# A change to a kernel

A Trainium2 kernel in raw Bass for eight cores. Each change is traced through the code before it is run; then its result is given, and at the end why.

## The inputs

From the reference program:

~~~python
D_MODEL = 1024
BATCH = 8
SEQ = 4096
DEPTH = 1
MEM_TOKENS = 256
RMS_EPS = 1e-5
D_MIX = D_MODEL
HEAD_DIM = 64
ATTN_WIDTH = D_MIX // 2
N_Q_HEADS = ATTN_WIDTH // HEAD_DIM
N_KV_HEADS = 2
Q_PER_KV = N_Q_HEADS // N_KV_HEADS
WINDOW = 128
ATTN_BLOCK = 128
ROT_DIM = HEAD_DIM // 4
ROPE_THETA = 500000.0
MAX_POS_OFFSET = 2048
SSD_WIDTH = D_MIX - ATTN_WIDTH
SSD_HEAD_DIM = 64
SSD_HEADS = SSD_WIDTH // SSD_HEAD_DIM
SSD_GROUPS = 2
SSD_HEADS_PER_GROUP = SSD_HEADS // SSD_GROUPS
SSD_STATE = 128
SSD_CONV = 4
SSD_CHUNK = 128
SSD_CONV_DIM = SSD_WIDTH + 2 * SSD_GROUPS * SSD_STATE
DT_MIN = 0.001
DT_MAX = 0.1
SPLIT_POINTS = (
    ATTN_WIDTH,
    ATTN_WIDTH + N_KV_HEADS * HEAD_DIM,
    ATTN_WIDTH + 2 * N_KV_HEADS * HEAD_DIM,
    ATTN_WIDTH + 2 * N_KV_HEADS * HEAD_DIM + SSD_WIDTH,
    ATTN_WIDTH + 2 * N_KV_HEADS * HEAD_DIM + SSD_WIDTH + SSD_CONV_DIM,
)
IN_PROJ_DIM = SPLIT_POINTS[-1] + SSD_HEADS
XATTN_HEADS = 4
XATTN_HEAD_DIM = 128
N_GROUPS = 4
~~~

The reference program's inputs, by name, type and shape, before any split over the cores:

~~~text
x: float32 [8, 4096, 1024]
mem: float32 [8, 256, 1024]
positions: int32 [8, 4096]
mix_norm_w: float32 [1, 1024]
w_in: float32 [1, 1024, 2312]
attn_sinks: float32 [1, 8]
ssd_conv_w: float32 [1, 4, 1024]
ssd_conv_b: float32 [1, 1024]
ssd_dt_bias: float32 [1, 8]
ssd_a_log: float32 [1, 8]
ssd_d: float32 [1, 8]
attn_out_norm_w: float32 [1, 512]
ssd_out_norm_w: float32 [1, 512]
w_out: float32 [1, 1024, 1024]
xattn_norm_w: float32 [1, 1024]
mem_norm_w: float32 [1, 1024]
xattn_w_q: float32 [1, 1024, 512]
xattn_w_kv: float32 [1, 1024, 1024]
xattn_w_o: float32 [1, 512, 1024]
ffn_norm_w: float32 [1, 1024]
router_group_w: float32 [1, 1024, 4]
router_group_b: float32 [1, 4]
router_expert_w: float32 [1, 1024, 32]
router_expert_b: float32 [1, 32]
expert_w_gate: float32 [1, 32, 1024, 256]
expert_w_up: float32 [1, 32, 1024, 256]
expert_w_down: float32 [1, 32, 256, 1024]
final_norm_w: float32 [1024]
~~~

## The kernel

This version passes the check below. Parts that the changes do not touch are left out, as marked.

~~~python
import numpy as np
import concourse.bass as bass
import concourse.mybir as mybir
from concourse.bass_utils import run_bass_kernel_spmd
F32 = mybir.dt.float32
BF16 = mybir.dt.bfloat16
I32 = mybir.dt.int32
AF = mybir.ActivationFunctionType
ALU = mybir.AluOpType
PI = float(np.pi)
D = 1024
# ... lines 12 to 19 stand in the diff
OOB = 1 << 20
CASTP = 8.0
EPSC = 32.0 * float(np.sqrt(1e-5))
NXG, NXT = 4, 2
I_E, I_EM, I_G, I_GM, I_OFF, I_TOK2, I_TRI, I_TOK, I_K, NIOT = 0, 32, 64, 68, 72, 104, 136, 264, 296, 328
class Sched:
    def __init__(self, nc):
# ... lines 27 to 32 left out
            self.sem[e] = nc.alloc_semaphore("s_" + e)
# ... lines 34 to 41 left out
        self.efree = {e: 0.0 for e in self.eng}
        self.kready = {}
# ... lines 44 to 50 stand in the diff
        for b in writes:
            t = max(t, self.kread_t.get(b, 0.0) + lat)
# ... lines 53 to 60 left out
    def _need(self, e, ev):
# ... lines 62 to 67 left out
        for k2, v2 in self.vc.get((k, v), {}).items():
            if self.waited[e].get(k2, 0) < v2:
                self.waited[e][k2] = v2
# ... lines 71 to 90 left out
    def op(self, e, fn, reads=(), writes=(), cost=0.5):
        self._model(e, reads, writes, cost)
        self.defer = {}
        self._deps(e, reads, writes)
        waits = list(self.defer.values())
        self.defer = None
        for (s_, v_) in waits[:-1]:
            self.eng[e].wait_ge(s_, v_)
        ins = fn(self.eng[e])
        first = ins
        if isinstance(ins, tuple):
            first, ins = ins
        if waits:
            first._wait_ge(*waits[-1])
        self.cnt[e] += 1
        ins.then_inc(self.sem[e], 1)
        vc_ = dict(self.waited[e])
        vc_[e] = max(vc_.get(e, 0), self.cnt[e] - 1)
        self.vc[(e, self.cnt[e])] = vc_
        self._record((e, self.cnt[e]), reads, writes)
    def dma(self, q, out, in_, key, reads=(), writes=(), **kw):
        nb = 1
        for d_ in out.shape:
            nb *= int(d_)
        nb *= 2 if out.dtype == BF16 else 4
        self._model(q, reads, writes, 2.0 + nb / 150e3, dma=True, occ=(nb / 175e3 if q == "pool" else 0.1))
        dk = ("d", key)
        if dk not in self.dsem:
            self.dsem[dk] = self.nc.alloc_semaphore("d_%d" % len(self.dsem))
            self.dcnt[dk] = 0
        self._deps(q, reads, writes)
        ins = self.eng[q].dma_start(out=out, in_=in_, **kw)
        self.dcnt[dk] += 16
        ins.then_inc(self.dsem[dk], 16)
        self.vc[(dk, self.dcnt[dk])] = dict(self.waited[q])
        self._record((dk, self.dcnt[dk]), reads, writes)
    def idma(self, fn, key, reads=(), writes=()):
        self._model("pool", reads, writes, 4.0, dma=True, occ=1.2)
        dk = ("d", key)
        if dk not in self.dsem:
            self.dsem[dk] = self.nc.alloc_semaphore("d_%d" % len(self.dsem))
# ... lines 132 to 163 left out
    def alloc(self, shape, dtype):
        esz = 2 if dtype == BF16 else 4
        n = int(np.prod(shape))
        nb = (n * esz + 31) // 32 * 32
        assert self.off + nb <= self.cap, ("SBUF arena overflow", self.off, nb, self.cap)
        a = self.t[:, self.off // 4:(self.off + nb) // 4]
        self.off += nb
        if dtype != F32:
            a = a.bitcast(dtype)
        a = a[:, 0:n]
        if len(shape) == 2:
            a = a.rearrange("p (a b) -> p a b", a=shape[0])
        elif len(shape) == 3:
            a = a.rearrange("p (a b c) -> p a b c", a=shape[0], b=shape[1])
        return a
def build(T, stop=99):
# ... lines 180 to 190 left out
def _build(T, chk):
# ... lines 192 to 197 left out
    nc = bass.Bass("TRN2", target_bir_lowering=False)
    def din(name, shape, dt=F32):
# ... lines 200 to 206 stand in the diff
    xq_d = din("xq", [D, 512])
    xkv_d = din("xkv", [D, 1024])
    xo_d = din("xo", [512, D])
# ... lines 210 to 216 left out
    tri_d = din("tri", [128, 128])
    rotm_d = din("rotm", [128, 128])
    out_d = nc.dram_tensor("out", [T, D], F32, kind="ExternalOutput").ap()
# ... lines 220 to 225 stand in the diff
    A = Arena(nc, 207 * 1024)
# ... lines 227 to 237 left out
        for _ in range(8):
# ... lines 239 to 243 left out
    def PSa(n=1):
        while True:
            free = [(ps_i[0] + d) % 8 for d in range(8) if not ps_busy[(ps_i[0] + d) % 8]]
            if len(free) >= n:
                take = free[:n]
                for i in take:
                    ps_busy[i] = True
                ps_i[0] = (take[-1] + 1) % 8
                return [(pst[:, i * 512:(i + 1) * 512], "ps%d" % i) for i in take]
            yield
    def PSr(*keys):
        for k in keys:
            ps_busy[int(k[2:])] = False
    def fsz(ap):
        n = 1
        for d in ap.shape[1:]:
            n *= int(d)
        return n
# ... lines 262 to 273 stand in the diff
        if op1 is None:
            S.op(eng, lambda e: e.tensor_scalar(out=out, in0=in0, scalar1=s1, scalar2=None, op0=op0), R, W,
                 cost=ecost(eng, out))
        else:
            S.op(eng, lambda e: e.tensor_scalar(out=out, in0=in0, scalar1=s1, scalar2=s2, op0=op0, op1=op1), R, W,
                 cost=ecost(eng, out))
    def stt(eng, out, in0, sc, in1, op0, op1, R, W):
        S.op(eng, lambda e: e.scalar_tensor_tensor(out=out, in0=in0, scalar=sc, in1=in1, op0=op0, op1=op1), R, W,
             cost=ecost(eng, out))
    def cp(eng, out, in_, R, W):
        if eng == "act":
            S.op(eng, lambda e: e.activation(out=out, in_=in_, func=AF.Copy), R, W, cost=ecost(eng, out))
        else:
            S.op(eng, lambda e: e.tensor_copy(out=out, in_=in_), R, W, cost=ecost(eng, out))
    def mm(lst, R, W):
        def f(e):
            first = None
            for (o, l, r, st, sp) in lst:
# ... lines 292 to 298 stand in the diff
            first = None
            for (o, i_) in lst:
# ... lines 301 to 306 left out
    def memset(eng, ap, v, W):
        S.op(eng, lambda e: e.memset(ap, v), (), W)
    cols = A.alloc([NCOL], F32)
    off_rows = A.off
    rows = A.alloc([NROW], F32)
    identf = A.alloc([128], F32)
# ... lines 313 to 319 stand in the diff
    jall = A.alloc([1032], F32)
    junk = jall[:, 0:1024]
# ... lines 322 to 326 left out
    S.dma("sp", cols, cols_d, "cols", writes=["cols"])
    S.dma("sp", rows, rows_d, "rows", writes=["rows"])
    S.dma("sp", identf, ident_d, "identf", writes=["identf"])
# ... lines 330 to 336 stand in the diff
    ts("dve", abc, abc, -1.0, None, ALU.mult, None, ["abc"], ["abc"])
    one_c = ones[:, 0:1]
    rotb = A.alloc([128], BF16)
    S.dma("sp", junk[:, 0:128], rotm_d, "junk", writes=["junk"])
    cp("dve", rotb, junk[:, 0:128], ["junk"], ["rotb"])
    slv = sl_d.rearrange("(a p c) o -> a p (c o)", a=3, p=128)
# ... lines 343 to 355 stand in the diff
        act(rstd, rstd, AF.Exp, [krs], [krs], scale=-0.5)
    mark0 = A.off
    Wf = A.alloc([8, 1792], BF16)
# ... lines 359 to 399 stand in the diff
    xc = A.alloc([8, 64], BF16)
# ... lines 401 to 407 stand in the diff
    smA = A.alloc([32], F32)
    memset("dve", halo, 0.0, ["halo%d" % c for c in range(8)])
    memset("dve", Sst, 0.0, ["Sst"])
    memset("dve", Sbf, 0.0, ["Sbf"])
    Wkv = Wo
# ... lines 413 to 419 stand in the diff
        ssc, rsc = sm[:, 10:11], sm[:, 11:12]
        for m in range(2):
            S.dma("sp", memx, mem_d[m * 128:(m + 1) * 128, :], "memx", writes=KMEMX)
# ... lines 423 to 458 left out
    for q_ in range(2):
        memset("dve", Vhs[q_][:, :, :, 64:65], 1.0, ["Vh%d_%d" % (q_, c) for c in range(5)])
        memset("dve", kThs[q_], 0.0, ["kTh%d" % q_])
    def XT(s_):
        return ["xT%d_%d" % (s_ % 2, j) for j in range(4)]
    def run_streams(gens):
        gens = list(gens)
# ... lines 466 to 484 left out
    def rstd_g(ss, rstd, inv_n, kss, krs):
        act(rstd, ss, AF.Ln, [kss, "epsc"], [krs], scale=inv_n, bias=epsc)
# ... lines 487 to 492 stand in the diff
            n = s_ * 4 + j
            kx = "xin%d" % j0
            kss, krs, kxn = "a1ss%d" % j0, "a1rs%d" % j0, "xn%d" % j0
            ssc = smA[:, j0 * 2:j0 * 2 + 1]
# ... lines 497 to 505 stand in the diff
            pbb = pb.bitcast(BF16)
# ... lines 507 to 548 stand in the diff
        qT, kTh = qTs[q_], kThs[q_]
        kqT, kkT = "qT%d" % q_, "kTh%d" % q_
        yield from wait(("trig", s_), ("swa", s_ - 2))
# ... lines 552 to 556 left out
        for (ca, outap, kout) in items:
# ... lines 558 to 569 left out
            tt("pool", outap, rt1, rt2, ALU.add, ["rt1", "rt2"], [kout])
# ... lines 571 to 580 stand in the diff
            xp = xpre[par]
            kxp = "xpre%d" % par
# ... lines 583 to 585 left out
            PSr(ka)
# ... lines 587 to 594 stand in the diff
            for jt in range(1, 4):
# ... lines 596 to 607 stand in the diff
            yield
# ... lines 609 to 633 stand in the diff
        qT, kTh, Vh = qTs[q_], kThs[q_], Vhs[q_]
        kqT, kkT = "qT%d" % q_, "kTh%d" % q_
        yield from wait(("rope", s_), ("a3", s_))
        ssc, rsc = smA[:, 8:9], smA[:, 9:10]
        for j in range(4):
            n = s_ * 4 + j
            tok = slice(j * 128, (j + 1) * 128)
# ... lines 641 to 663 stand in the diff
                    for b in blocks:
                        pi = (i % 2) * 2 + i // 2
                        lst.append((pO[:, i * 65:(i + 1) * 65], Pb[b][:, pi * 128:(pi + 1) * 128], Vh[:, j + b, g, :],
                                    b == blocks[0], b == blocks[-1]))
                mm(lst, ["P0", "P1", "Vh%d_%d" % (q_, j), "Vh%d_%d" % (q_, j + 1)], [kO])
                yield
                pOv = pO[:, 0:260].rearrange("p (i d) -> p i d", i=4)
# ... lines 671 to 674 left out
                tt("dve", attn[:, g * 256:(g + 1) * 256].rearrange("p (i d) -> p i d", i=4), pOv[:, :, 0:64],
# ... lines 676 to 696 stand in the diff
            yield from wait(("ssdT", n - 2))
# ... lines 698 to 740 stand in the diff
               XACT, [kcb])
            yield
            tt("dve", cbm, pcb[:, 0:256].rearrange("p (g l) -> p g l", g=2),
# ... lines 744 to 763 stand in the diff
        XACT = ["xact%d_%d" % (p_, c) for c in range(8)]
        for j in range(4):
            n = s_ * 4 + j
            q_ = n % 2
            yield from wait(("ssdF", n))
# ... lines 769 to 777 stand in the diff
               XACT + ["Sbf"], [kyo])
            yield
            mm([(pst_[:, g * 256:(g + 1) * 256], xsB_[:, 512 + g * 128:512 + (g + 1) * 128],
# ... lines 781 to 817 stand in the diff
        FL[("ssd", s_)] = True
# ... lines 819 to 827 stand in the diff
            tr([(pbb[:, c * 128:(c + 1) * 128], mx_[:, c * 128:(c + 1) * 128]) for c in range(8)], identb,
               ["mixA%d" % (j % 2), "mixB%d" % (j % 2), "identb"], [kb])
# ... lines 830 to 834 left out
            for hf in range(2):
                (po, ko), = yield from PSa(1)
# ... lines 837 to 847 stand in the diff
        for e_ in range(4 * st, 4 * st + 4):
# ... lines 849 to 854 left out
                yield
# ... lines 856 to 871 stand in the diff
        chk(8)
    chk(9)
    A_keys = list(S.last_w.keys())
    A.off = mark0
# ... lines 876 to 886 left out
    smB = A.alloc([32], F32)
# ... lines 888 to 890 left out
    A.off = mark0 + NPRE * 12288
# ... lines 892 to 899 left out
    A.off = markM
# ... lines 901 to 911 left out
    posi = A.alloc([8], I32)
# ... lines 913 to 933 left out
        ssc, rsc = smB[:, par * 2:par * 2 + 1], smB[:, par * 2 + 1:par * 2 + 2]
        kss, krs, kxn = "lass%d" % par, "lars%d" % par, "x2n%d" % par
        for s_ in range(NSTP):
# ... lines 937 to 962 left out
        for s_ in range(NSTP):
# ... lines 964 to 996 left out
        ssc = smB[:, 12 + par:13 + par]
        kss = "xoss%d" % par
        for s_ in range(NSTP):
# ... lines 1000 to 1063 left out
        for s_ in range(NSTP):
# ... lines 1065 to 1162 left out
    for q_ in (-1, -2):
# ... lines 1164 to 1180 left out
    A.off = markM
    S.fence([k for k in S.last_w.keys() if not k.startswith("Wp")])
# ... lines 1183 to 1211 left out
    pc, kc_ = PS()
# ... lines 1213 to 1224 left out
    eid, tst, kk, ge1, ge2, lt32, s12, w_ = col[0:8]
# ... lines 1226 to 1257 left out
    ts("dve", fl, pv[:, 0:96], 8191.5, None, ALU.is_ge, None, [kv_], ["fl"])
    stt("dve", itok, fl, -8192.0, pv[:, 0:96], ALU.mult, ALU.add, ["fl", kv_], ["itok"])
# ... lines 1260 to 1267 stand in the diff
        return nc.values_load(pri[row:row + 1, t:t + 1], engines=[EN[e]], min_val=0, max_val=mx,
# ... lines 1269 to 1315 left out
        pb, kb = bank(t % 2)
        pbb = pb.bitcast(BF16)
# ... lines 1318 to 1320 left out
        pb, kb = bank(t % 2)
# ... lines 1322 to 1326 left out
        pb, kb = bank(2 + t % 2)
# ... lines 1328 to 1335 left out
        pb, kb = bank(2 + t % 2)
# ... lines 1337 to 1339 left out
        pb, kb = bank(4)
        pbb = pb.bitcast(BF16)
# ... lines 1342 to 1348 left out
        for hf in range(2):
# ... lines 1350 to 1358 left out
    def sq(t):
        ss = smB[:, 16 + t % 4:17 + t % 4]
        act(sqo, zb[t % 4][:, 0:1025], AF.Square, ZK(t), ["junk", "fss%d" % (t % 4)], scale=1.0 / 32, accum_out=ss)
# ... lines 1362 to 1368 stand in the diff
        ts("dve", wsel, fnw, fl[:, t:t + 1], omf[:, t:t + 1], ALU.mult, ALU.add, ["fl", "omf", "rows"],
# ... lines 1370 to 1409 left out
def _prep_shared(inp):
# ... lines 1411 to 1426 left out
    kd = [np.concatenate([k[:, g * 64:(g + 1) * 64]] * 2, axis=1) for g in range(2)]
# ... lines 1428 to 1431 left out
        d_ = m_ % 64
# ... lines 1433 to 1436 left out
    def colv(vv):
        return np.asarray(vv, f32).reshape(8, 128).T
    cols = np.zeros((128, NCOL), f32)
# ... lines 1440 to 1444 left out
    cw = np.asarray(inp["ssd_conv_w"], f32)[0]
    for c in range(8):
# ... lines 1447 to 1460 stand in the diff
    rows1[R_ALOG:R_ALOG + 8] = inp["ssd_a_log"][0]
# ... lines 1462 to 1469 stand in the diff
                                              np.asarray(inp["router_expert_w"], f32)[0]], axis=1))
    gu = np.concatenate([np.asarray(inp["expert_w_gate"], f32)[0].reshape(32, 8, 128, 256),
# ... lines 1472 to 1498 left out
def run(inp, T, stop=99):
# ... lines 1500 to 1502 left out
    for b in range(NCORES):
# ... lines 1504 to 1510 stand in the diff
def kernel(**inputs):
    return run(inputs, SEQ)
~~~

## The check

Each version is built for the chip and then run in the instruction-level simulator with its race detector on. The run must end, and the outputs must be finite and agree with the reference within bounds. A version can fail by a data race, a semaphore race, a deadlock, NaN or inf, wrong values, a read of memory that it has not written, or a refusal by the build. The simulator fills memory that was never written with NaN and refuses most reads of bytes that still belong to an earlier tile. The race detector takes semaphore waits and drains, with what follows from them, as order. Queue order serves between TensorE's matmuls and transposes, except in the row-tile case below; on another engine it does not order a compute instruction's write after an earlier compute instruction's read, whatever the distance. It also counts as data races, when nothing orders them, two engines on one PSUM bank and 32-partition quadrant, reads included; two matmuls from different row tiles of one tiling mode into one bank and quadrant; and two Pool instructions in which different Q7 cores both read or both write the same 16 partitions, the cores being counted from each operand's start partition. A wait on an engine's compute instruction covers its earlier compute instructions. Most reads of SBUF or PSUM bytes last written under another tensor's name are refused, padding included.

## Change 1, to the kernel above

~~~diff
--- before.py
+++ after.py
@@ -12,8 +12,8 @@
 NCORES = 8
 SEQ = 4096
 MEMT = 256
-C_MIXW, C_XAW, C_MEMW, C_FFNW, C_CONVB, C_CONVW, C_INVF, NCOL = 0, 8, 16, 24, 32, 40, 72, 73
-R_SINK, R_DTB, R_ALOG, R_DSK, R_RB, R_ANW, R_SNW, R_FNW, NROW = 0, 8, 16, 24, 32, 68, 580, 1092, 2116
+C_MIXW, C_XAW, C_MEMW, C_FFNW, C_CONVB, C_CONVW, C_INVF, C_MXN, NCOL = 0, 8, 16, 24, 32, 40, 72, 73, 81
+R_SINK, R_DTB, R_ALOG, R_DSK, R_RB, R_FNW, NROW = 0, 8, 16, 24, 32, 68, 1092
 REG = 4224
 NT = 95
 NRING = 11
@@ -44,7 +44,7 @@
         self.kread_t = {}
         self.last_finish = 0.0
     def _model(self, e, reads, writes, dur, dma=False, occ=0.1):
-        lat = 0.35
+        lat = 0.12
         t = self.efree[e]
         for b in list(reads) + list(writes):
             t = max(t, self.kready.get(b, 0.0) + lat)
@@ -200,7 +200,7 @@
         return nc.dram_tensor(name, list(shape), dt, kind="ExternalInput").ap()
     x_d = din("x", [T, D])
     mem_d = din("mem", [MEMT, D])
-    pos_d = din("pos", [128, T], I32)
+    pos_d = din("pos", [128, T // 16], I32)
     wf_d = din("wf", [D, 1792])
     wt_d = din("wt", [D, 648])
     wo_d = din("wo", [D, D])
@@ -220,6 +220,7 @@
     x2_d = nc.dram_tensor("x2scr", [T, D], F32).ap()
     xn_d = nc.dram_tensor("xnscr", [T, D], BF16).ap()
     wb_d = nc.dram_tensor("wbscr", [32 * 128, 6144], BF16).ap()
+    tg_d = nc.dram_tensor("trigtab", [4, 8, T], F32).ap()
     sl_d = nc.dram_tensor("slots", [33 * REG, 2], I32).ap()
     _NC[0] = nc
     S = Sched(nc)
@@ -262,12 +263,18 @@
     def ecost(eng, out):
         n = fsz(out)
         if eng == "act":
-            return 0.28 + n / 1200.0
+            return 0.2 + n / 1250.0
         if eng == "pool":
             return 0.15 + n / 450.0
-        return 0.07 + n / 960.0
+        return 0.12 + n / 900.0
+    tset = {AF.Exp: 0, AF.Ln: 1, AF.Silu: 2, AF.Sin: 2}
+    tcur = [0]
     def act(out, in_, func, R, W, **kw):
-        S.op("act", lambda e: e.activation(out=out, in_=in_, func=func, **kw), R, W, cost=ecost("act", out))
+        c = ecost("act", out)
+        if func in tset and tset[func] != tcur[0]:
+            tcur[0] = tset[func]
+            c += 1.3
+        S.op("act", lambda e: e.activation(out=out, in_=in_, func=func, **kw), R, W, cost=c)
     def tt(eng, out, in0, in1, op, R, W):
         S.op(eng, lambda e: e.tensor_tensor(out=out, in0=in0, in1=in1, op=op), R, W, cost=ecost(eng, out))
     def ts(eng, out, in0, s1, s2, op0, op1, R, W):
@@ -292,7 +299,8 @@
                 i = e.matmul(o, lhsT=l, rhs=r, start=st, stop=sp)
                 first = first or i
             return (first, i)
-        c = sum(max(0.06, fsz(r) / 2400.0 + 0.005) * (4.0 if l.dtype == F32 else 1.0) for (o, l, r, st, sp) in lst)
+        c = 0.1 + sum(max(0.2, fsz(r) / 480.0) if l.dtype == F32 else max(0.11, fsz(r) / 1850.0)
+                      for (o, l, r, st, sp) in lst)
         S.op("pe", f, R, W, cost=c)
     def tr(lst, idn, R, W):
         def f(e):
@@ -313,7 +321,7 @@
     identb = A.alloc([128], BF16)
     trif = A.alloc([128], F32)
     trib = A.alloc([128], BF16)
-    ntrib = A.alloc([128], BF16)
+    ntrf = A.alloc([128], F32)
     ones = A.alloc([128], F32)
     esink = A.alloc([8], F32)
     abc = A.alloc([8], F32)
@@ -330,7 +338,7 @@
     S.dma("sp", trif, tri_d, "trif", writes=["trif"])
     cp("dve", identb, identf, ["identf"], ["identb"])
     cp("dve", trib, trif, ["trif"], ["trib"])
-    ts("dve", ntrib, trif, -1.0, 1.0, ALU.mult, ALU.add, ["trif"], ["ntrib"])
+    ts("dve", ntrf, trif, -1.0, 1.0, ALU.mult, ALU.add, ["trif"], ["ntrf"])
     memset("dve", ones, 1.0, ["ones"])
     act(esink, rows[:, R_SINK:R_SINK + 8], AF.Exp, ["rows"], ["esink"])
     act(abc, rows[:, R_ALOG:R_ALOG + 8], AF.Exp, ["rows"], ["abc"])
@@ -343,13 +351,15 @@
     memset("dve", junk.bitcast(I32)[:, 0:726], OOB, ["junk"])
     for i in range(3):
         S.dma("sp", slv[i], junk.bitcast(I32)[:, 0:726], "slots", reads=["junk"], writes=["slots"])
-    mbias = [A.alloc([2, 128], BF16) for _ in range(2)]
-    ts("dve", mbias[0], trif.unsqueeze(1).to_broadcast([128, 2, 128]), -30000.0, None, ALU.mult, None,
+    mbias = [A.alloc([4, 128], BF16) for _ in range(2)]
+    ts("dve", mbias[0], trif.unsqueeze(1).to_broadcast([128, 4, 128]), -30000.0, None, ALU.mult, None,
        ["trif"], ["mbias"])
-    ts("dve", mbias[1], trif.unsqueeze(1).to_broadcast([128, 2, 128]), 30000.0, -30000.0, ALU.mult, ALU.add,
+    ts("dve", mbias[1], trif.unsqueeze(1).to_broadcast([128, 4, 128]), 30000.0, -30000.0, ALU.mult, ALU.add,
        ["trif"], ["mbias"])
     epsc = A.alloc([1], F32)
     memset("dve", epsc, 1e-5, ["epsc"])
+    nhalf = A.alloc([2], F32)
+    memset("dve", nhalf, -0.5, ["nhalf"])
     chk(1)
     def rstd_chain(ss, rstd, inv_n, kss, krs):
         act(rstd, ss, AF.Ln, [kss, "epsc"], [krs], scale=inv_n, bias=epsc)
@@ -359,41 +369,45 @@
     Wt = A.alloc([8, 648], BF16)
     Wo = A.alloc([8, 1024], BF16)
     for kc in range(8):
-        S.dma("pool", Wf[:, kc, :], wf_d[kc * 128:(kc + 1) * 128, :], "Wf", writes=["Wf"])
+        S.dma("pool", Wf[:, kc, :], wf_d[kc * 128:(kc + 1) * 128, :], "Wf%d" % kc, writes=["Wf%d" % kc])
     S.dma("pool", Wt, wt_d.rearrange("(c p) n -> p c n", p=128), "Wt", writes=["Wt"])
+    def fold(W, kc, k, c0):
+        ts("dve", W[:, kc, :], W[:, kc, :], cols[:, c0 + kc:c0 + kc + 1], None, ALU.mult, None, [k, "cols"], [k])
+    WF = ["Wf%d" % kc for kc in range(8)]
+    def fold_gen():
+        for kc in range(8):
+            fold(Wf, kc, WF[kc], C_MIXW)
+            yield
+        for kc in range(8):
+            fold(Wt, kc, "Wt", C_MIXW)
+            yield
     xin = [A.alloc([1024], F32) for _ in range(2)]
-    xrs = [A.alloc([1024], F32)]
+    xrs = [A.alloc([1024], F32) for _ in range(2)]
     xn = [A.alloc([1024], BF16) for _ in range(2)]
     xT = [A.alloc([8, 512], BF16) for _ in range(2)]
-    posi = A.alloc([512], I32)
     COS = A.alloc([512], F32)
     SIN = A.alloc([512], F32)
-    tgk = A.alloc([512], F32)
-    tgi = A.alloc([512], I32)
     qTs = [A.alloc([4, 512], BF16) for _ in range(2)]
     kThs = [A.alloc([2, 640], BF16) for _ in range(2)]
     Vhs = [A.alloc([5, 2, 65], BF16) for _ in range(2)]
     rt1 = A.alloc([512], F32)
     rt2 = A.alloc([512], F32)
     qab = A.alloc([512], BF16)
-    tga, tgr = rt1, rt2
     xpre = [A.alloc([515], F32) for _ in range(2)]
     halo = A.alloc([8, 3], F32)
-    cacc = [A.alloc([512], F32) for _ in range(2)]
+    cacc = [A.alloc([512], F32) for _ in range(4)]
     xacts = [A.alloc([8, 512], BF16) for _ in range(2)]
     xsB2 = [A.alloc([768], BF16) for _ in range(2)]
     zss = [[A.alloc([512], BF16) for _ in range(4)] for _ in range(2)]
-    dtts = [[A.alloc([8], F32) for _ in range(4)] for _ in range(2)]
+    dtts = [A.alloc([4, 8], F32) for _ in range(2)]
+    das = [A.alloc([4, 8], F32) for _ in range(2)]
+    edec = [A.alloc([3, 4, 8], F32) for _ in range(2)]
+    dtds = [A.alloc([4, 8], F32) for _ in range(2)]
     Pb = [A.alloc([512], BF16) for _ in range(2)]
     attn = A.alloc([512], F32)
     mix = [A.alloc([1024], BF16) for _ in range(2)]
     mixT = A.alloc([8, 128], BF16)
-    da = A.alloc([8], F32)
-    cumtot = A.alloc([16], F32)
-    ecum2 = [A.alloc([16], F32) for _ in range(2)]
-    dte = A.alloc([8], F32)
-    dtd = A.alloc([8], F32)
-    dabc = A.alloc([8, 128], F32)
+    drhs = A.alloc([8, 128], F32)
     segc = A.alloc([8, 128], F32)
     cbm = A.alloc([2, 128], F32)
     MT = A.alloc([8, 128], BF16)
@@ -401,7 +415,7 @@
     xdte2 = [A.alloc([8, 64], BF16) for _ in range(2)]
     off_y1 = A.off
     y1 = A.alloc([8, 64], F32)
-    y2 = A.alloc([8, 64], F32)
+    y2s = [A.alloc([8, 64], F32) for _ in range(2)]
     Sst = A.alloc([8, 64], F32)
     Sbf = A.alloc([8, 64], BF16)
     den = A.alloc([8], F32)
@@ -413,7 +427,7 @@
     memT = segc.rearrange("p a b -> p (a b)").bitcast(BF16).rearrange("p (a b) -> p a b", a=8)
     memx = A.view(off_y1, [1024], F32)
     memn = MT.rearrange("p a b -> p (a b)")
-    KWKV, KMEMX, KMEMN, KMEMT = ["Wo"], ["y1", "y2"], ["MT"], ["segc"]
+    KWKV, KMEMX, KMEMN, KMEMT = ["Wo"], ["y1", "y2_0"], ["MT"], ["segc0", "segc1"]
     S.dma("pool", Wkv, xkv_d.rearrange("(c p) n -> p c n", p=128), "Wkv", writes=KWKV)
     memset("dve", Vm[:, :, :, 128:129], 1.0, ["Vm"])
     def memkv_gen():
@@ -487,6 +501,10 @@
         yield
         act(rstd, rstd, AF.Exp, [krs], [krs], scale=-0.5)
         yield
+    def rstd_p(ss, rstd, kss, krs):
+        n_ = fsz(ss)
+        S.op("pool", lambda e: e.scalar_tensor_tensor(out=rstd, in0=ss, scalar=1e-5, in1=nhalf[:, 0:n_], op0=ALU.add,
+                                                      op1=ALU.pow), [kss, "nhalf"], [krs], cost=0.7)
     def a1_gen(s_, j0):
         xt_ = xT[s_ % 2]
         for j in (j0, j0 + 2):
@@ -497,9 +515,10 @@
             rsc = smA[:, j0 * 2 + 1:j0 * 2 + 2]
             S.dma("sp", xin[j0], x_d[n * 128:(n + 1) * 128, :], kx, writes=[kx])
             yield
-            act(junk, xin[j0], AF.Square, [kx], ["junk", kss], accum_out=ssc)
-            yield
-            yield from rstd_g(ssc, rsc, 1.0 / D, kss, krs)
+            act(junk, xin[j0], AF.Square, [kx], ["junk", kss], scale=1.0 / 32, accum_out=ssc)
+            yield
+            rstd_p(ssc, rsc, kss, krs)
+            yield
             act(xn[j0], xin[j0], AF.Copy, [kx, krs], [kxn], scale=rsc)
             yield
             (pb, kb), = yield from PSa(1)
@@ -507,42 +526,58 @@
             tr([(pbb[:, c * 128:(c + 1) * 128], xn[j0][:, c * 128:(c + 1) * 128]) for c in range(8)], identb,
                [kxn, "identb"], [kb])
             yield
-            tt("dve", xt_[:, :, j * 128:(j + 1) * 128], pbb.rearrange("p (c t) -> p c t", c=8),
-               cols[:, C_MIXW:C_MIXW + 8].unsqueeze(2).to_broadcast([128, 8, 128]), ALU.mult,
-               [kb, "cols"], [XT(s_)[j]])
+            cp("dve", xt_[:, :, j * 128:(j + 1) * 128], pbb.rearrange("p (c t) -> p c t", c=8), [kb], [XT(s_)[j]])
             PSr(kb)
             yield
     FL = {}
     def wait(*ks):
         while not all(FL.get(k) for k in ks):
             yield
+    NCT = T // 16
+    tgw = [cacc[i] for i in range(4)]
+    tgS = [tgw[i][:, 0:NCT] for i in range(4)]
+    def trig_all():
+        KT = ["cacc0", "cacc1", "cacc2", "cacc3"]
+        ang, tga, tgr, out_ = tgS
+        tgi = out_.bitcast(I32)
+        S.dma("sp", tgi, pos_d, "posi", writes=[KT[3]])
+        cp("dve", ang, tgi, [KT[3]], [KT[0]])
+        yield
+        ts("dve", ang, ang, cols[:, C_INVF:C_INVF + 1], None, ALU.mult, None, [KT[0], "cols"], [KT[0]])
+        yield
+        for (rows_, shift) in (((0, 1), PI / 2), ((2, 3), 0.0)):
+            ts("dve", tga, ang, shift, None, ALU.add, None, [KT[0]], [KT[1]])
+            yield
+            ts("dve", tgr, tga, 1.0 / (2 * PI), None, ALU.mult, None, [KT[1]], [KT[2]])
+            yield
+            cp("dve", tgi, tgr, [KT[2]], [KT[3]])
+            yield
+            cp("dve", tgr, tgi, [KT[3]], [KT[2]])
+            yield
+            stt("dve", tga, tgr, -2 * PI, tga, ALU.mult, ALU.add, [KT[2], KT[1]], [KT[1]])
+            yield
+            ts("dve", tga, tga, -PI, PI, ALU.max, ALU.min, [KT[1]], [KT[1]])
+            yield
+            for k in rows_:
+                act(out_, tga, AF.Sin, [KT[1]], [KT[3]], scale=(-1.0 if k == 2 else 1.0))
+                yield
+                S.dma("sp", tg_d[k].rearrange("f (b c) -> (f b) c", b=16), out_, "tgw%d" % k, reads=[KT[3]],
+                      writes=["tg%d" % k])
+                yield
+        FL["trigall"] = True
     def trig_gen(s_):
-        yield from wait(("rope", s_ - 1))
-        S.dma("sp", posi, pos_d[:, s_ * 512:(s_ + 1) * 512], "posi", writes=["posi"])
-        cp("dve", tgk, posi, ["posi"], ["tgk"])
+        yield from wait(("rope", s_ - 1), "trigall")
+        for (tab, ktab, k0) in ((COS, "COS", 0), (SIN, "SIN", 2)):
+            for h in range(2):
+                S.dma("sp", tab[h * 64:h * 64 + 16, :],
+                      tg_d[k0:k0 + 2, :, s_ * 512:(s_ + 1) * 512].rearrange("k f c -> (k f) c"), ktab,
+                      reads=["tg%d" % k0, "tg%d" % (k0 + 1)], writes=[ktab])
         yield
-        ts("dve", tgk, tgk, cols[:, C_INVF:C_INVF + 1], None, ALU.mult, None, ["tgk", "cols"], ["tgk"])
-        yield
-        for (tab, ktab, shift) in ((SIN, "SIN", 0.0), (COS, "COS", PI / 2)):
-            ts("dve", tga, tgk, shift, None, ALU.add, None, ["tgk"], ["rt1"])
-            yield
-            ts("dve", tgr, tga, 1.0 / (2 * PI), None, ALU.mult, None, ["rt1"], ["rt2"])
-            yield
-            cp("dve", tgi, tgr, ["rt2"], ["tgi"])
-            yield
-            cp("dve", tgr, tgi, ["tgi"], ["rt2"])
-            yield
-            stt("dve", tga, tgr, -2 * PI, tga, ALU.mult, ALU.add, ["rt2", "rt1"], ["rt1"])
-            yield
-            ts("dve", tga, tga, -PI, PI, ALU.max, ALU.min, ["rt1"], ["rt1"])
-            yield
-            act(tab, tga, AF.Sin, ["rt1"], [ktab])
-            yield
         FL[("trig", s_)] = True
     def proj_fm(s_, c, pb, kb):
         xt_ = xT[s_ % 2]
         mm([(pb, Wf[:, kc, c * 128:(c + 1) * 128], xt_[:, kc, :], kc == 0, kc == 7) for kc in range(8)],
-           ["Wf"] + XT(s_), [kb])
+           WF + XT(s_), [kb])
         return pb, kb
     def rope_gen(s_):
         q_ = s_ % 2
@@ -571,10 +606,10 @@
             yield
         FL[("rope", s_)] = True
     def conv_gen(s_, par):
-        q_ = s_ % 2
-        xact = xacts[q_]
         yield from wait(("ssd", s_ - 2))
         for c in range(par, 8, 2):
+            hb = c // 4
+            yield from wait(("silu", s_, hb - 1))
             (pa, ka), = yield from PSa(1)
             proj_fm(s_, 6 + c, pa, ka)
             yield
@@ -587,8 +622,8 @@
             yield
             cp("pool", halo[:, c, :], xp[:, 512:515], [kxp], ["halo%d" % c])
             yield
-            ac = cacc[par]
-            kac = "cacc%d" % par
+            ac = cacc[c % 4]
+            kac = "cacc%d" % (c % 4)
             ts("dve", ac, xp[:, 0:512], cols[:, C_CONVW + c * 4:C_CONVW + c * 4 + 1], None, ALU.mult, None,
                [kxp, "cols"], [kac])
             yield
@@ -596,12 +631,34 @@
                 stt("dve", ac, xp[:, jt:jt + 512], cols[:, C_CONVW + c * 4 + jt:C_CONVW + c * 4 + jt + 1], ac,
                     ALU.mult, ALU.add, [kxp, "cols", kac], [kac])
                 yield
-            act(xact[:, c, :], ac, AF.Silu, [kac, "cols"], ["xact%d_%d" % (q_, c)], bias=cols[:, C_CONVB + c:C_CONVB + c + 1])
-            yield
-        FL[("conv", s_, par)] = True
+            FL[("cacc", s_, c)] = True
+    def silu_gen(s_):
+        q_ = s_ % 2
+        xact, zs = xacts[q_], zss[q_]
+        xt_ = xT[s_ % 2]
+        FL[("silu", s_, -1)] = True
+        yield from wait(("ssd", s_ - 2), "trigall")
+        for hb in range(2):
+            yield from wait(*[("cacc", s_, hb * 4 + i) for i in range(3)])
+            pz = yield from PSa(2)
+            for i, j in enumerate((2 * hb, 2 * hb + 1)):
+                mm([(pz[i][0], xt_[:, kc, j * 128:(j + 1) * 128], Wt[:, kc, 0:512], kc == 0, kc == 7) for kc in range(8)],
+                   ["Wt", XT(s_)[j]], [pz[i][1]])
+                yield
+            yield from wait(*[("cacc", s_, hb * 4 + i) for i in range(4)])
+            for c in range(hb * 4, hb * 4 + 4):
+                act(xact[:, c, :], cacc[c % 4], AF.Silu, ["cacc%d" % (c % 4), "cols"], ["xact%d_%d" % (q_, c)],
+                    bias=cols[:, C_CONVB + c:C_CONVB + c + 1])
+            for i, j in enumerate((2 * hb, 2 * hb + 1)):
+                act(zs[j], pz[i][0], AF.Silu, [pz[i][1]], ["zs%d_%d" % (q_, j)])
+                PSr(pz[i][1])
+            FL[("silu", s_, hb)] = True
+            yield
+        FL[("conv", s_, 0)] = FL[("conv", s_, 1)] = True
     def a3_gen(s_):
         q_ = s_ % 2
-        zs, dtt, Vh = zss[q_], dtts[q_], Vhs[q_]
+        dtt, Vh, da, dtd, ed = dtts[q_], Vhs[q_], das[q_], dtds[q_], edec[q_]
+        kdt, kda, kdd, ked = "dt%d" % q_, "da%d" % q_, "dtd%d" % q_, "ed%d" % q_
         yield from wait(("swa", s_ - 2), ("ssd", s_ - 2))
         if s_ > 0:
             cp("pool", Vh[:, 0, :, :], Vhs[1 - q_][:, 4, :, :], ["Vh%d_4" % (1 - q_)], ["Vh%d_0" % q_])
@@ -609,25 +666,31 @@
         xt_ = xT[s_ % 2]
         for j in range(4):
             tok = slice(j * 128, (j + 1) * 128)
-            (p1, k1), (p2, k2) = yield from PSa(2)
-            mm([(p1, xt_[:, kc, tok], Wt[:, kc, 0:512], kc == 0, kc == 7) for kc in range(8)], ["Wt", XT(s_)[j]], [k1])
-            yield
-            act(zs[j], p1, AF.Silu, [k1], ["zs%d_%d" % (q_, j)])
-            PSr(k1)
-            yield
+            (p2, k2), = yield from PSa(1)
             mm([(p2[:, 0:136], xt_[:, kc, tok], Wt[:, kc, 512:648], kc == 0, kc == 7) for kc in range(8)],
                ["Wt", XT(s_)[j]], [k2])
             yield
             cp("dve", Vh[:, 1 + j, :, 0:64], p2[:, 0:128].rearrange("p (g d) -> p g d", g=2), [k2], ["Vh%d_%d" % (q_, 1 + j)])
             yield
-            tt("dve", dtt[j], p2[:, 128:136], rows[:, R_DTB:R_DTB + 8], ALU.add, [k2, "rows"], ["dt%d_%d" % (q_, j)])
+            tt("dve", dtt[:, j, :], p2[:, 128:136], rows[:, R_DTB:R_DTB + 8], ALU.add, [k2, "rows"], [kdt])
             PSr(k2)
             yield
-        for j in range(4):
-            act(dtt[j], dtt[j], AF.Exp, ["dt%d_%d" % (q_, j)], ["dt%d_%d" % (q_, j)])
-            yield
-            act(dtt[j], dtt[j], AF.Ln, ["dt%d_%d" % (q_, j), "ones"], ["dt%d_%d" % (q_, j)], bias=one_c)
-            yield
+        act(dtt, dtt, AF.Exp, [kdt], [kdt])
+        yield
+        act(dtt, dtt, AF.Ln, [kdt, "ones"], [kdt], bias=one_c)
+        yield
+        tt("dve", da, dtt, abc.unsqueeze(1).to_broadcast([128, 4, 8]), ALU.mult, [kdt, "abc"], [kda])
+        yield
+        daf = da.rearrange("p j h -> p (j h)")
+        (pc, kc_), = yield from PSa(1)
+        mm([(pc[:, i * 32:(i + 1) * 32], w_, daf, True, True) for i, w_ in enumerate((trif, ones, ntrf))],
+           ["trif", "ones", "ntrf", kda], [kc_])
+        yield
+        act(ed, pc[:, 0:96].rearrange("p (i j h) -> p i j h", i=3, j=4), AF.Exp, [kc_], [ked])
+        PSr(kc_)
+        yield
+        tt("dve", dtd, dtt, ed[:, 2], ALU.mult, [kdt, ked], [kdd])
+        yield
         FL[("a3", s_)] = True
     def swa_gen(s_):
         q_ = s_ % 2
@@ -641,23 +704,23 @@
             blocks = [0, 1] if n > 0 else [1]
             for g in range(2):
                 pS = {}
-                banks_ = yield from PSa(2 * len(blocks))
+                banks_ = yield from PSa(len(blocks))
                 for bi_, b in enumerate(blocks):
-                    pS[b] = (banks_[2 * bi_], banks_[2 * bi_ + 1])
+                    pS[b] = banks_[bi_]
                     kt = slice((b + j) * 128, (b + j + 1) * 128)
+                    lst = [(pS[b][0], identb, mbias[b].rearrange("p i q -> p (i q)"), True, False)]
                     for hf in range(2):
                         pr = slice(hf * 64, (hf + 1) * 64)
-                        mm([(pS[b][hf][0][:, 0:256], identb, mbias[b].rearrange("p i q -> p (i q)"), True, False)] +
-                           [(pS[b][hf][0][:, ii * 128:(ii + 1) * 128], kTh[pr, g, kt], qT[pr, 2 * g + ii, tok], False, ii == 1)
-                            for ii in range(2)], [kkT, kqT, "identb", "mbias"], [pS[b][hf][1]])
-                        yield
+                        for ii in range(2):
+                            o_ = (hf * 2 + ii) * 128
+                            lst.append((pS[b][0][:, o_:o_ + 128], kTh[pr, g, kt], qT[pr, 2 * g + ii, tok], False,
+                                        hf == 1 and ii == 1))
+                    mm(lst, [kkT, kqT, "identb", "mbias"], [pS[b][1]])
+                    yield
                 for b in blocks:
-                    kp = "P%d" % b
-                    for hf in range(2):
-                        act(Pb[b][:, hf * 256:(hf + 1) * 256], pS[b][hf][0][:, 0:256], AF.Exp, [pS[b][hf][1]], [kp],
-                            scale=0.125)
-                        PSr(pS[b][hf][1])
-                        yield
+                    act(Pb[b], pS[b][0], AF.Exp, [pS[b][1]], ["P%d" % b], scale=0.125)
+                    PSr(pS[b][1])
+                    yield
                 (pO, kO), = yield from PSa(1)
                 lst = []
                 for i in range(4):
@@ -676,21 +739,21 @@
                    den[:, 4:8].unsqueeze(2).to_broadcast([128, 4, 64]), ALU.mult, [kO, "den"], ["attn"])
                 PSr(kO)
                 yield
-            act(junk[:, 0:512], attn, AF.Square, ["attn"], ["junk", "swss"], accum_out=ssc)
-            yield
-            yield from rstd_g(ssc, rsc, 1.0 / 512, "swss", "swrs")
+            act(junk[:, 0:512], attn, AF.Square, ["attn"], ["junk", "swss"], scale=float(512 ** -0.5), accum_out=ssc)
+            yield
+            rstd_p(ssc, rsc, "swss", "swrs")
+            yield
             yield from wait(("op", n - 2))
-            stt("dve", mix[j % 2][:, 0:512], attn, rsc, rows[:, R_ANW:R_ANW + 512], ALU.mult, ALU.mult,
-                ["attn", "swrs", "rows"], ["mixA%d" % (j % 2)])
+            ts("dve", mix[j % 2][:, 0:512], attn, rsc, None, ALU.mult, None, ["attn", "swrs"], ["mixA%d" % (j % 2)])
             yield
             FL[("swa_c", n)] = True
         FL[("swa", s_)] = True
-    PYD = {}
     def ssdF_gen(s_):
         p_ = s_ % 2
-        xact, dtt = xacts[p_], dtts[p_]
+        xact, dtt, da, dtd = xacts[p_], dtts[p_], das[p_], dtds[p_]
+        kd, kda, kdd = "dt%d" % p_, "da%d" % p_, "dtd%d" % p_
         XACT = ["xact%d_%d" % (p_, c) for c in range(8)]
-        yield from wait(("conv", s_, 0), ("conv", s_, 1), ("a3", s_))
+        yield from wait(("a3", s_))
         for j in range(4):
             n = s_ * 4 + j
             q_ = n % 2
@@ -698,43 +761,29 @@
             tok = slice(j * 128, (j + 1) * 128)
             xsB_, kxs = xsB2[q_], "xsB%d" % q_
             xdte_, kxd = xdte2[q_], "xdte%d" % q_
-            ecum_, kec = ecum2[q_], "ecum%d" % q_
-            kd = "dt%d_%d" % (p_, j)
-            tt("dve", da, dtt[j], abc, ALU.mult, [kd, "abc"], ["da"])
-            yield
-            (pc, kc_), = yield from PSa(1)
-            mm([(pc[:, 0:8], trif, da, True, True), (pc[:, 8:16], ones, da, True, True)], ["trif", "ones", "da"], [kc_])
-            yield
-            cp("dve", cumtot, pc[:, 0:16], [kc_], ["cumtot"])
-            PSr(kc_)
+            tt("pool", drhs, da[:, j, :].unsqueeze(2).to_broadcast([128, 8, 128]),
+               trif.unsqueeze(1).to_broadcast([128, 8, 128]), ALU.mult, [kda, "trif"], ["drhs"])
             yield
             pR = yield from PSa(2)
             for hb in range(2):
-                mm([(pR[hb][0][:, r * 128:(r + 1) * 128], da[:, hb * 4 + r:hb * 4 + r + 1].to_broadcast([128, 128]), trif,
-                     True, True) for r in range(4)], ["da", "trif"], [pR[hb][1]])
-                yield
+                mm([(pR[hb][0], ntrf, drhs[:, hb * 4:(hb + 1) * 4, :].rearrange("p h l -> p (h l)"), True, True)],
+                   ["ntrf", "drhs"], [pR[hb][1]])
+                yield
+            for hb in range(2):
+                act(segc[:, hb * 4:(hb + 1) * 4, :].rearrange("p h l -> p (h l)"), pR[hb][0], AF.Exp, [pR[hb][1]],
+                    ["segc%d" % hb])
+                PSr(pR[hb][1])
+                yield
+            yield from wait(("conv", s_, 0))
             (pb, kb), = yield from PSa(1)
             pbb = pb.bitcast(BF16)
             tr([(pbb[:, c * 128:(c + 1) * 128], xact[:, c, tok]) for c in range(6)], identb, XACT + ["identb"], [kb])
             yield
-            act(ecum_, cumtot, AF.Exp, ["cumtot"], [kec])
-            yield
-            tt("dve", dte, cumtot[:, 8:16], cumtot[:, 0:8], ALU.subtract, ["cumtot"], ["dte"])
-            yield
-            act(dte, dte, AF.Exp, ["dte"], ["dte"])
-            yield
             cp("act", xsB_, pbb[:, 0:768], [kb], [kxs])
             PSr(kb)
             yield
             xs3 = xsB_[:, 0:512].rearrange("p (h d) -> p h d", h=8)
-            tt("dve", dtd, dtt[j], dte, ALU.mult, [kd, "dte"], ["dtd"])
-            yield
-            for h in range(8):
-                ts("dve", segc[:, h, :], pR[h // 4][0][:, (h % 4) * 128:(h % 4 + 1) * 128], cumtot[:, h:h + 1], 0.0,
-                   ALU.subtract, ALU.min, [pR[h // 4][1], "cumtot"], ["segc"])
-                yield
-            PSr(pR[0][1], pR[1][1])
-            act(segc, segc, AF.Exp, ["segc"], ["segc"])
+            tt("pool", xc, xs3, dtt[:, j, :].unsqueeze(2).to_broadcast([128, 8, 64]), ALU.mult, [kxs, kd], ["xc"])
             yield
             (pcb, kcb), = yield from PSa(1)
             mm([(pcb[:, g * 128:(g + 1) * 128], xact[:, 4 + g, tok], xact[:, 6 + g, tok], True, True) for g in range(2)],
@@ -744,20 +793,23 @@
                trif.unsqueeze(1).to_broadcast([128, 2, 128]), ALU.mult, [kcb, "trif"], ["cbm"])
             PSr(kcb)
             yield
-            tt("dve", xc, xs3, dtt[j].unsqueeze(2).to_broadcast([128, 8, 64]), ALU.mult, [kxs, kd], ["xc"])
-            yield
-            tt("pool", xdte_, xs3, dtd.unsqueeze(2).to_broadcast([128, 8, 64]), ALU.mult, [kxs, "dtd"], [kxd])
-            yield
             for g in range(2):
                 tt("dve", MT[:, g * 4:(g + 1) * 4, :], segc[:, g * 4:(g + 1) * 4, :],
-                   cbm[:, g, :].unsqueeze(1).to_broadcast([128, 4, 128]), ALU.mult, ["segc", "cbm"], ["MT"])
-                yield
+                   cbm[:, g, :].unsqueeze(1).to_broadcast([128, 4, 128]), ALU.mult, ["segc%d" % g, "cbm"], ["MT"])
+                yield
+            tt("pool", xdte_, xs3, dtd[:, j, :].unsqueeze(2).to_broadcast([128, 8, 64]), ALU.mult, [kxs, kdd], [kxd])
+            yield
+            tt("pool", y2s[q_], xs3, rows[:, R_DSK:R_DSK + 8].unsqueeze(2).to_broadcast([128, 8, 64]), ALU.mult,
+               [kxs, "rows"], ["y2_%d" % q_])
+            yield
             (pyd, kyd), = yield from PSa(1)
             mm([(pyd[:, h * 64:(h + 1) * 64], MT[:, h, :], xc[:, h, :], True, True) for h in range(8)],
                ["MT", "xc"], [kyd])
-            PYD[n] = (pyd, kyd)
+            yield
+            tt("dve", y2s[q_], y2s[q_], pyd.rearrange("p (h d) -> p h d", h=8), ALU.add, ["y2_%d" % q_, kyd], ["y2_%d" % q_])
+            PSr(kyd)
+            yield
             FL[("ssdF", n)] = True
-            yield
     def ssdT_gen(s_):
         p_ = s_ % 2
         xact, zs = xacts[p_], zss[p_]
@@ -769,9 +821,7 @@
             tok = slice(j * 128, (j + 1) * 128)
             xsB_, kxs = xsB2[q_], "xsB%d" % q_
             xdte_, kxd = xdte2[q_], "xdte%d" % q_
-            ecum_, kec = ecum2[q_], "ecum%d" % q_
-            xs3 = xsB_[:, 0:512].rearrange("p (h d) -> p h d", h=8)
-            pyd, kyd = PYD.pop(n)
+            ed, kec = edec[p_], "ed%d" % p_
             (pyo, kyo), (pst_, kst) = yield from PSa(2)
             mm([(pyo[:, g * 256:(g + 1) * 256], xact[:, 6 + g, tok],
                  Sbf[:, g * 4:(g + 1) * 4, :].rearrange("p h d -> p (h d)"), True, True) for g in range(2)],
@@ -781,37 +831,32 @@
                  xdte_[:, g * 4:(g + 1) * 4, :].rearrange("p h d -> p (h d)"), True, True) for g in range(2)],
                [kxs, kxd], [kst])
             yield
-            tt("pool", y2, xs3, rows[:, R_DSK:R_DSK + 8].unsqueeze(2).to_broadcast([128, 8, 64]), ALU.mult,
-               [kxs, "rows"], ["y2"])
-            yield
-            tt("dve", y1, pyo.rearrange("p (h d) -> p h d", h=8), ecum_[:, 0:8].unsqueeze(2).to_broadcast([128, 8, 64]),
-               ALU.mult, [kyo, kec], ["y1"])
-            yield
-            tt("dve", y1, y1, pyd.rearrange("p (h d) -> p h d", h=8), ALU.add, ["y1", kyd], ["y1"])
-            PSr(kyo, kyd)
-            yield
-            tt("dve", Sst, Sst, ecum_[:, 8:16].unsqueeze(2).to_broadcast([128, 8, 64]), ALU.mult, ["Sst", kec], ["Sst"])
+            tt("dve", Sst, Sst, ed[:, 1, j, :].unsqueeze(2).to_broadcast([128, 8, 64]), ALU.mult, ["Sst", kec], ["Sst"])
             yield
             tt("dve", Sst, Sst, pst_.rearrange("p (h d) -> p h d", h=8), ALU.add, ["Sst", kst], ["Sst"])
             PSr(kst)
             yield
             cp("act", Sbf, Sst, ["Sst"], ["Sbf"])
             yield
-            tt("dve", y1, y1, y2, ALU.add, ["y1", "y2"], ["y1"])
+            tt("dve", y1, pyo.rearrange("p (h d) -> p h d", h=8), ed[:, 0, j, :].unsqueeze(2).to_broadcast([128, 8, 64]),
+               ALU.mult, [kyo, kec], ["y1"])
+            PSr(kyo)
+            yield
+            tt("dve", y1, y1, y2s[q_], ALU.add, ["y1", "y2_%d" % q_], ["y1"])
             yield
             y1f = y1.rearrange("p h d -> p (h d)")
-            tt("dve", y1f, y1f, zs[j], ALU.mult, ["y1", "zs%d_%d" % (p_, j)], ["y1"])
+            tt("pool", y1f, y1f, zs[j], ALU.mult, ["y1", "zs%d_%d" % (p_, j)], ["y1"])
             yield
             for g in range(2):
-                act(junk[:, 0:256], y1f[:, g * 256:(g + 1) * 256], AF.Square, ["y1"], ["junk", "sdss"],
+                act(junk[:, 0:256], y1f[:, g * 256:(g + 1) * 256], AF.Square, ["y1"], ["junk", "sdss"], scale=1.0 / 16,
                     accum_out=smA[:, 12 + g:13 + g])
                 yield
-            yield from rstd_g(smA[:, 12:14], smA[:, 14:16], 1.0 / 256, "sdss", "sdrs")
+            rstd_p(smA[:, 12:14], smA[:, 14:16], "sdss", "sdrs")
+            yield
             yield from wait(("op", n - 2))
             for g in range(2):
-                stt("dve", mix[j % 2][:, 512 + g * 256:512 + (g + 1) * 256], y1f[:, g * 256:(g + 1) * 256],
-                    smA[:, 14 + g:15 + g], rows[:, R_SNW + g * 256:R_SNW + (g + 1) * 256], ALU.mult, ALU.mult,
-                    ["y1", "sdrs", "rows"], ["mixB%d" % (j % 2)])
+                ts("dve", mix[j % 2][:, 512 + g * 256:512 + (g + 1) * 256], y1f[:, g * 256:(g + 1) * 256],
+                   smA[:, 14 + g:15 + g], None, ALU.mult, None, ["y1", "sdrs"], ["mixB%d" % (j % 2)])
                 yield
             FL[("ssd_c", n)] = True
             FL[("ssdT", n)] = True
@@ -819,9 +864,11 @@
     def op_gen(s_):
         for j in range(4):
             n = s_ * 4 + j
-            kx = "xrs0"
+            kx = "xrs%d" % (n % 2)
+            xr = xrs[n % 2]
+            S.dma("sp", xr, x_d[n * 128:(n + 1) * 128, :], kx, writes=[kx])
+            yield
             yield from wait(("swa_c", n), ("ssd_c", n))
-            S.dma("sp", xrs[0], x_d[n * 128:(n + 1) * 128, :], kx, writes=[kx])
             (pb, kb), = yield from PSa(1)
             pbb = pb.bitcast(BF16)
             mx_ = mix[j % 2]
@@ -837,11 +884,11 @@
                 mm([(po, mixT[:, kc, :], Wo[:, kc, hf * 512:(hf + 1) * 512], kc == 0, kc == 7) for kc in range(8)],
                    ["mixT", "Wo"], [ko])
                 yield
-                tt("dve", xrs[0][:, hf * 512:(hf + 1) * 512], po, xrs[0][:, hf * 512:(hf + 1) * 512], ALU.add,
+                tt("dve", xr[:, hf * 512:(hf + 1) * 512], po, xr[:, hf * 512:(hf + 1) * 512], ALU.add,
                    [ko, kx], [kx])
                 PSr(ko)
                 yield
-            S.dma("sp", x2_d[n * 128:(n + 1) * 128, :], xrs[0], kx, reads=[kx], writes=["x2d%d" % n])
+            S.dma("sp", x2_d[n * 128:(n + 1) * 128, :], xr, kx, reads=[kx], writes=["x2d%d" % n])
             yield
     def cast_gen(st):
         t_ = max(S.efree.values())
@@ -856,16 +903,20 @@
     for k_ in ("swa", "ssd", "op", "ssdT", "rope"):
         FL[(k_, -1)] = True
         FL[(k_, -2)] = True
-    run_streams([a1_gen(0, 0), a1_gen(0, 1), trig_gen(0)])
-    g0 = [rope_gen(0), conv_gen(0, 0), conv_gen(0, 1), a3_gen(0), memkv_gen()]
+    for (tab, ktab, v_) in ((COS, "COS", 1.0), (SIN, "SIN", 0.0)):
+        memset("pool", tab, v_, [ktab])
+    run_streams([a1_gen(0, 0), a1_gen(0, 1), trig_all(), trig_gen(0), fold_gen()])
+    g0 = [rope_gen(0), conv_gen(0, 0), conv_gen(0, 1), silu_gen(0), a3_gen(0), memkv_gen()]
     if NST > 1:
         g0 += [a1_gen(1, 0), a1_gen(1, 1), trig_gen(1)]
     run_streams(g0)
     S.dma("pool", Wo, wo_d.rearrange("(c p) n -> p c n", p=128), "Wo", writes=["Wo"])
+    for kc in range(8):
+        fold(Wo, kc, "Wo", C_MXN)
     for st in range(NST):
         gens = [swa_gen(st), ssdF_gen(st), ssdT_gen(st), op_gen(st), cast_gen(st)]
         if st + 1 < NST:
-            gens += [rope_gen(st + 1), conv_gen(st + 1, 0), conv_gen(st + 1, 1), a3_gen(st + 1)]
+            gens += [rope_gen(st + 1), conv_gen(st + 1, 0), conv_gen(st + 1, 1), silu_gen(st + 1), a3_gen(st + 1)]
         if st + 2 < NST:
             gens += [a1_gen(st + 2, 0), a1_gen(st + 2, 1), trig_gen(st + 2)]
         run_streams(gens)
@@ -1260,8 +1311,6 @@
     cp("dve", wt_, pv[:, 96:192], [kv_], ["wt_"])
     ts("dve", omf, fl, -1.0, 1.0, ALU.mult, ALU.add, ["fl"], ["omf"])
     sqo = jwide[:, 0:1025]
-    nhalf = smB[:, 20:21]
-    memset("dve", nhalf, -0.5, ["nhalf"])
     fnw = rows[:, R_FNW:R_FNW + 1024]
     def vload(e, row, t, mx):
         S._deps(e, ["pri"], [])
@@ -1362,7 +1411,7 @@
     def fin1(t):
         ss = smB[:, 16 + t % 4:17 + t % 4]
         kss = "fss%d" % (t % 4)
-        tt("pool", ss, ss, nhalf, ALU.pow, [kss, "nhalf"], [kss])
+        tt("pool", ss, ss, nhalf[:, 0:1], ALU.pow, [kss, "nhalf"], [kss])
     def fin2(t):
         ss = smB[:, 16 + t % 4:17 + t % 4]
         kss = "fss%d" % (t % 4)
@@ -1447,14 +1496,10 @@
         for j in range(4):
             cols[:, C_CONVW + c * 4 + j] = cw[j, c * 128:(c + 1) * 128]
     inv = (np.float32(500000.0) ** (-np.arange(0, 16, 2, dtype=np.float32) / np.float32(16))).astype(f32)
-    invf = np.zeros(128, f32)
-    for p_ in range(128):
-        d_ = p_ % 64
-        if d_ < 8:
-            invf[p_] = -inv[d_]
-        elif d_ < 16:
-            invf[p_] = inv[d_ - 8]
+    invf = np.repeat(inv, 16)
     cols[:, C_INVF] = invf
+    cols[:, C_MXN:C_MXN + 8] = colv(np.concatenate([np.asarray(inp["attn_out_norm_w"], f32)[0],
+                                                    np.asarray(inp["ssd_out_norm_w"], f32)[0]]))
     rows1 = np.zeros(NROW, f32)
     rows1[R_SINK:R_SINK + 8] = inp["attn_sinks"][0]
     rows1[R_DTB:R_DTB + 8] = inp["ssd_dt_bias"][0]
@@ -1462,8 +1507,6 @@
     rows1[R_DSK:R_DSK + 8] = inp["ssd_d"][0]
     rows1[R_RB:R_RB + 4] = inp["router_group_b"][0]
     rows1[R_RB + 4:R_RB + 36] = inp["router_expert_b"][0]
-    rows1[R_ANW:R_ANW + 512] = inp["attn_out_norm_w"][0]
-    rows1[R_SNW:R_SNW + 512] = inp["ssd_out_norm_w"][0]
     rows1[R_FNW:R_FNW + 1024] = inp["final_norm_w"]
     rows = np.ascontiguousarray(np.broadcast_to(rows1, (128, NROW)))
     wr = np.ascontiguousarray(np.concatenate([np.asarray(inp["router_group_w"], f32)[0],
@@ -1504,7 +1547,7 @@
         m = dict(shared)
         m["x"] = np.ascontiguousarray(np.asarray(inp["x"], np.float32)[b, :T])
         m["mem"] = np.ascontiguousarray(np.asarray(inp["mem"], np.float32)[b])
-        m["pos"] = np.ascontiguousarray(np.broadcast_to(np.asarray(inp["positions"], np.int32)[b, :T][None, :], (128, T)))
+        m["pos"] = np.ascontiguousarray(np.tile(np.asarray(inp["positions"], np.int32)[b, :T].reshape(16, T // 16), (8, 1)))
         in_maps.append(m)
     res = run_bass_kernel_spmd(nc, in_maps, core_ids=list(range(NCORES)))
     return np.stack([np.asarray(r["out"], np.float32) for r in res.results], axis=0)
~~~

### Trace

1. Hunks in order.
- Column and row tables: `C_MXN` added (NCOL 81); `R_ANW` and `R_SNW` dropped (NROW 1092).
- `_model`, `ecost`, the table-switch cost and the `mm` cost: planning numbers only.
- `pos_d` becomes [128, T//16]; DRAM table `tg_d` [4, 8, T] is new.
- `ntrib` becomes fp32 `ntrf`; `mbias` widens to [4,128]; `nhalf` [2] is new.
- `Wf` gets a key per kc; `fold` multiplies norm weights into Wf, Wt and Wo.
- Buffers: two `xrs`, four `cacc`, new `das`, `edec`, `dtds`, `drhs`, `y2s`; the trig temporaries go.
- `rstd_p`: Pool add and pow. `trig_all` and `trig_gen` work through DRAM.
- `conv_gen` is split and `silu_gen` is new; `a3_gen` does the decay sums.
- `swa_gen`: one score bank per block in place of two.
- `ssdF`/`ssdT` are reworked; `op_gen` alternates `xrs`; host tables follow.

2. Space. Phase A changes, in bytes: cols +32, rows -4096, ntrf +256, mbias +1024, nhalf +32, xrs +4096, posi/tgk/tgi -6144, cacc +4096, das +256, edec +768, dtds +256, removed small tiles -288, y2s +2048. The net is +2336. The total cannot be formed from the printed lines. `mark0` moves down by 2752. `memx` at `off_y1` needs 4096 bytes: y1 (2048) plus `y2s[0]` (2048), and `KMEMX` names exactly `"y1", "y2_0"`.

3. Trig table. Partition f*16+b holds position block b, and `np.repeat(inv, 16)` gives inv[f] there. Row k=2 uses scale -1, so SIN partitions 0..7 hold -sin and 8..15 hold +sin, matching the old signs. For T=4096, NCT=256 fits cacc's 512 columns. Are the unwritten partitions of COS read as NaN? `memset("pool", tab, v_, [ktab])` fills all 128 first, and the two DMAs name the same key, so each waits for the previous write. The `tg%d` keys order the reload after the stores, and `KT[3]` orders the reuse of `out_` after its DMA read.

4. `rstd_p` computes (ss + 1e-5)^-0.5, with ss already a mean because Square now carries scale 1/32, 512^-0.5 or 1/16. Operands are all SBUF. Pool pow already occurs in `fin1`; the Trainium skill does not say whether Pool takes the scalar-tensor-tensor form. That remains a small build risk. `nhalf` sits below `mark0`, so `fin1` still finds it.

5. Folding. `xT` loses the C_MIXW factor and Wf and Wt gain it by input row; Wo row kc*128+p gains `C_MXN`, attention first and SSD second, as `mix` is laid out. Wo's fold follows its DMA under key "Wo". The values agree.

6. Decay. `trif` masks s<=l, so `ntrf` masks k>m. Both agree with the old arithmetic, and exponents stay nonpositive.

7. Generators. Can `conv_gen` and `silu_gen` block each other? At c=4 conv waits for ("silu", s, 0); silu sets -1 at once and sets 0 after caccs 0..3, which conv produces without needing 0. Silu holds two banks while the fourth cacc is pending, and conv needs one of the other six; `ssdF` frees `pR` before it waits for conv. No cycle appears. The SiLU writes precede the "conv" flag, and keys give the hardware waits.

8. Attention scores. The old code gave each hf its own bank: `pS[b] = (banks_[2 * bi_], banks_[2 * bi_ + 1])`. The new one gives one: `pS[b] = banks_[bi_]`. For s_=0, j=0, n=0, blocks=[1], g=0, the list issued by a single `mm` is:
- identity times mbias, K=128, columns 0..511, start True;
- hf=0: `kTh[0:64, ...]`, columns 0..127 and 128..255;
- hf=1: `kTh[64:128, ...]`, columns 256..383 and 384..511.

Each output has M=128, so all four quadrants of one 2 KiB bank are written. The columns are disjoint, and the single start flag on the first matmul makes the accumulation itself correct.

9. Are the hf=0 and hf=1 matmuls ordered? The Trainium skill, on TensorE, says the row tile comes from where lhsT and rhs start in SBUF, and matmuls on different row groups run concurrently. Here K=64 starts at partition 0 and then 64: two row tiles of one tiling mode. The PSUM page of the Trainium skill says different row tiles may not access one bank at the same time, that software must synchronise them, and that disjoint columns collide too. The check likewise withholds queue order across row tiles.

10. What could separate them? `f(e)` in `mm` issues the list back to back; `op` attaches waits to the first instruction and an increment to the last. No wait stands between the second hf=0 matmul and the first hf=1 matmul. The identity matmul precedes all four and separates none of them. A middle trip (n=16, blocks [0,1]) repeats this in two banks, and the last (n=31, g=1) does so too. The old second bank was what kept the row tiles apart.

11. Remaining places. `op_gen` issues the `xrs` load before its flag wait, but key `xrs%d` holds it until the store two tiles earlier has read the buffer. `y2s` alternates on n%2 under its own key. Banks from `PSa` are released by keys that later writers inherit.

12. Weighing. The row-tile conflict in `mm(lst, [kkT, kqT, "identb", "mbias"], [pS[b][1]])` is present from the first score bank on every schedule. A build refusal over the Pool operation would come earlier, but no printed fact supports it. The forecast is a PSUM data race between two row tiles in one bank.

Verdict before the run: it fails with a data race (chance of passing: 6 in 100).

### Result

The version was refused by the build.

~~~text
ValueError: I-101: Engine Pool is invalid for TensorScalarPtr instruction. Must be DVE. A scalar_tensor_tensor runs only on the Vector engine (DVE), and the compiler refuses the program. Use nc.vector.scalar_tensor_tensor
  line 520, in a1_gen: rstd_p(ssc, rsc, kss, krs)
  line 506, in rstd_p: S.op("pool", lambda e: e.scalar_tensor_tensor(out=rstd, in0=ss, scalar=1e-5, in1=nhalf[:, 0:n_], op0=ALU.add,
  line 99, in op: ins = fn(self.eng[e])
  line 506, in <lambda>: S.op("pool", lambda e: e.scalar_tensor_tensor(out=rstd, in0=ss, scalar=1e-5, in1=nhalf[:, 0:n_], op0=ALU.add,
~~~

## Trying a fix

Line 520 in `a1_gen` calls `rstd_p`, whose new line 506 issues `scalar_tensor_tensor` on "pool". The message refuses that as TensorScalarPtr, allowed only on DVE. Step 4 raised this risk without settling it. The repair must compute (ss + 1e-5)^-0.5 on Pool in permitted forms: two `tensor_tensor` operations, add `epsc`, then pow `nhalf`, as `fin1` does. Mending the helper covers all three callers; the other printed `stt` calls name "dve". Steps 8 to 10 find a second fault behind it: K=64 matmuls from partitions 0 and 64 enter one score bank unordered.

~~~diff
--- before.py
+++ after.py
@@ -504,6 +504,6 @@
     def rstd_p(ss, rstd, kss, krs):
         n_ = fsz(ss)
-        S.op("pool", lambda e: e.scalar_tensor_tensor(out=rstd, in0=ss, scalar=1e-5, in1=nhalf[:, 0:n_], op0=ALU.add,
-                                                      op1=ALU.pow), [kss, "nhalf"], [krs], cost=0.7)
+        tt("pool", rstd, ss, epsc.to_broadcast([128, n_]), ALU.add, [kss, "epsc"], [krs])
+        tt("pool", rstd, rstd, nhalf[:, 0:n_], ALU.pow, [krs, "nhalf"], [krs])
     def a1_gen(s_, j0):
         xt_ = xT[s_ % 2]
@@ -716,5 +716,8 @@
                             lst.append((pS[b][0][:, o_:o_ + 128], kTh[pr, g, kt], qT[pr, 2 * g + ii, tok], False,
                                         hf == 1 and ii == 1))
-                    mm(lst, [kkT, kqT, "identb", "mbias"], [pS[b][1]])
+                        mm(lst, [kkT, kqT, "identb", "mbias"], [pS[b][1]])
+                        if hf == 0:
+                            S.eng["pe"].wait_ge(S.sem["pe"], S.cnt["pe"])
+                        lst = []
                     yield
                 for b in blocks:
~~~

Both Pool operations follow forms printed elsewhere, and the count in `S.cnt["pe"]` includes the `hf` 0 matmuls, so the wait orders the two row tiles. The refusal came after the phase A allocations, so those fit. Risks are the broadcast of `epsc`, the left-out handling of a same-engine dependency on Pool, a left-out encoding of semaphore counts, and a further fault in the reworked generators that the refusal hid. A pass is somewhat likelier than not. Chance of passing: 66 in 100.

The patched version passed the check.

The pass confirms that the two `tensor_tensor` operations are accepted on Pool and that the values hold; nothing was run on a chip. For the check this cures the refusal. "as `fin1` does" holds for the pow only; the add form is `rope_gen`'s. The added wait follows the check's row-tile rule, but no run tested it alone. It gives up the overlap of the two `hf` halves.

## Why change 1 failed

The rule comes from the build: the instruction that `scalar_tensor_tensor` makes belongs to the Vector engine, whatever ALU operations it carries. `op` calls `ins = fn(self.eng[e])`, so the engine named is tested while the kernel is being built. Before the change these reciprocal roots came from `rstd_g`, two activations on the Scalar engine, so Pool was never given the instruction there.

On a chip. The build refuses this version, so no program exists and nothing reaches a chip.

The trace in hindsight. Step 4 found the line and left it open as "a small build risk"; step 12 then set it aside because "no printed fact supports it". The support offered, "Pool pow already occurs in `fin1`", concerns `tt("pool", ss, ss, nhalf, ALU.pow, ...)`, which is a `tensor_tensor`. It shows that Pool accepts the `pow` operation, not that it accepts another instruction. In the printed code of the passing kernel every `stt` call names `"dve"`, while Pool is given `tt` and `cp`; the new line was the first Pool use of that instruction in print, and it sat in the first stream run.

Steps 8 to 10 followed a second suspicion, row tiles at partitions 0 and 64 in one bank. It rests on a skill page and on the stated check. The refusal came first, and the patched version already holds a wait between the halves, so no run shows the race itself. The forecast of a data race was therefore wrong about the message, and its ground remains untested. The byte sum in step 2 recounts to +2336.

To carry over. When a change moves an operation to another engine, check that the engine takes the instruction itself, not only its ALU operation. Passing code that issues the same instruction on that engine is evidence of this; a `tensor_tensor` with `pow` on Pool says nothing of `scalar_tensor_tensor` there.
